# A change to a kernel

A Trainium2 kernel in Tile. Each change is traced through the code before it is run; then its result is given, and at the end why.

## The inputs

From the reference program:

~~~python
D_MODEL = 1024
BATCH = 1
SEQ = 128
DEPTH = 2
DEC_BATCH = 1
DEC_SEQ = 512
PAST_LEN = 128
GRID_W = 64
N_AB = (DEPTH + 1) // 2
N_CD = DEPTH // 2
N_MOD = 9
D_FF = 2816
NORM_EPS = 1e-6
SHORT_CONV = 3
A_HEAD = 64
A_HEADS = 8
A_WIDTH = A_HEADS * A_HEAD
A_DECAY_LORA = 64
A_ICLR_LORA = 64
A_GATE_LORA = 128
A_GN_EPS = 64e-5
A_SPLITS = (A_WIDTH, 2 * A_WIDTH, 3 * A_WIDTH, 3 * A_WIDTH + 2 * A_DECAY_LORA, 3 * A_WIDTH + 2 * A_DECAY_LORA + 2 * A_ICLR_LORA)
A_COLS = A_SPLITS[-1] + A_GATE_LORA
B_HEADS = 4
B_DK = 128
B_DV = 128
B_WIDTH = B_HEADS * B_DV
B_CHUNK = 64
B_COLS = 4 * B_WIDTH + 4 * B_HEADS
AB_COLS = A_COLS + B_COLS
C_HEADS = 8
C_Q_RANK = 384
C_KV_RANK = 256
C_NOPE = 64
C_ROPE = 32
C_V = 64
C_WIDTH = C_HEADS * C_V
C_COLS = C_Q_RANK + C_KV_RANK + C_ROPE
ROPE_BASE = 10000.0
Q_BLOCK = 128
D_WIDTH = 512
D_ORDER = 2
D_BANDS = 16
D_EMB = 1 + 2 * D_BANDS
D_FILTER_HIDDEN = 64
D_DECAY_TARGET = 1e-2
D_FAST_PCT = 0.3
D_SLOW_PCT = 1.5
~~~

The reference program's inputs, by name, type and shape:

~~~text
x_prompt: float32 [1, 128, 1024]
x_sample: float32 [1, 512, 1024]
state_rwkv: float32 [1, 1, 2, 8, 64, 64]
state_gdn: float32 [1, 1, 2, 4, 128, 128]
cache_ckv: float32 [1, 1, 128, 256]
cache_kpe: float32 [1, 1, 128, 32]
c: float32 [1, 1024]
c_ctx: float32 [1024]
w_mod: float32 [2, 1024, 9216]
b_mod: float32 [2, 9216]
norm_ffn1: float32 [2, 1024]
norm_mix: float32 [2, 1024]
norm_ffn2: float32 [2, 1024]
ffn1_w_gu: float32 [2, 1024, 5632]
ffn1_w_down: float32 [2, 2816, 1024]
ffn2_w_gu: float32 [2, 1024, 5632]
ffn2_w_down: float32 [2, 2816, 1024]
w_out: float32 [2, 1024, 1024]
ab_w_in: float32 [1, 1024, 3984]
rwkv_mu: float32 [1, 1920]
rwkv_w0: float32 [1, 2, 512]
rwkv_w_up: float32 [1, 2, 64, 512]
rwkv_a0: float32 [1, 2, 512]
rwkv_a_up: float32 [1, 2, 64, 512]
rwkv_g_up: float32 [1, 128, 512]
rwkv_k_k: float32 [1, 512]
rwkv_k_a: float32 [1, 512]
rwkv_r_k: float32 [1, 8, 64]
rwkv_ln_w: float32 [1, 512]
rwkv_ln_b: float32 [1, 512]
gdn_conv: float32 [1, 3, 1536]
gdn_a_log: float32 [1, 2, 4]
gdn_dt_bias: float32 [1, 2, 4]
gdn_norm: float32 [1, 128]
cd_w_in: float32 [1, 1024, 2208]
mla_q_norm: float32 [1, 384]
mla_w_uq: float32 [1, 384, 768]
mla_kv_norm: float32 [1, 256]
mla_w_ukv: float32 [1, 256, 1024]
hy_conv: float32 [1, 3, 1536]
hy_w1: float32 [1, 33, 64]
hy_b1: float32 [1, 64]
hy_w2: float32 [1, 64, 64]
hy_b2: float32 [1, 64]
hy_w3: float32 [1, 64, 2048]
hy_freq: float32 [1, 2, 64]
hy_bias: float32 [1, 2, 512]
final_norm: float32 [1024]
~~~

## The kernel

This version passes the check below. Parts that the changes do not touch are left out, as marked.

~~~python
import math
import numpy as np
import concourse.bass as bass
import concourse.tile as tile
from concourse import mybir
F32 = mybir.dt.float32
F32R = mybir.dt.float32r
AF = mybir.ActivationFunctionType
ALU = mybir.AluOpType
PSUM = bass.MemoryType.PSUM
DRAM = bass.MemoryType.DRAM
P = 128
# ... lines 13 to 16 left out
H = T // 2
KD = D // P
# ... lines 19 to 21 left out
NG = 5
# ... lines 23 to 26 left out
NSB = 7
# ... lines 28 to 30 left out
HID = ("hidh0", "hidl0", "hidh1", "hidl1")
# ... lines 32 to 34 left out
CH = 64
NCH = T // CH
# ... lines 37 to 41 left out
def _field(name, n, at=[0]):
# ... lines 43 to 51 left out
def _cfield(name, n, at=[0]):
# ... lines 53 to 70 left out
    two = lambda m: np.concatenate([m, m], 0).astype(f)
# ... lines 72 to 90 left out
def _hyena_consts():
# ... lines 92 to 94 left out
    for L, order in ((LP, np.arange(LP)), (LS, _evenodd())):
# ... lines 96 to 98 left out
        lin = np.append(f(1e-4) * (f(1) - step) + f(15) * step, f(15)).astype(f)
        ang = f(2.0 * math.pi / L) * t[:, None] * lin
        feats.append(np.concatenate([tn[:, None], np.cos(ang), -np.sin(ang)], 1).astype(f)[order].T)
        lo, hi = math.log(1e-2) / 1.5, math.log(1e-2) / 0.3
        step = np.arange(511, dtype=f) / f(511)
        deltas = np.abs(np.append(f(lo) * (f(1) - step) + f(hi) * step, f(hi)).astype(f))
        win.append(np.exp(-tn[:, None] * deltas).astype(f)[order])
# ... lines 106 to 127 left out
def _pack(i):
# ... lines 129 to 138 left out
        at, n = COLS[name]
        cols[:, at:at + n] = np.asarray(a).reshape(n, P).T
    def rows(name, a, where):
        at, n = COLS[name]
# ... lines 143 to 166 left out
    gate = np.full(P, -1)
    for s in range(2):
        for d in range(2):
            for hh in range(4):
                gate[64 * s + 32 * d + hh] = base + 2048 + 8 * d + 4 * s + hh
    lst = [gate]
    for hh in range(4):
# ... lines 174 to 218 left out
class K:
    def __init__(self, tc, I, O):
        self.tc, self.nc, self.I, self.O = tc, tc.nc, I, O
# ... lines 222 to 236 left out
    def t(self, pool, shape, tag, dt=F32, bufs=None):
        bufs = self.bufs.setdefault((id(pool), tag), bufs)
        kw = {} if bufs is None else {"bufs": bufs}
        return pool.tile(shape, dt, tag=tag, name=self.name(tag), **kw)
    def mm(self, out, lhsT, rhs, start=True, stop=True):
        self.nc.tensor.matmul(out=out, lhsT=lhsT, rhs=rhs, start=start, stop=stop)
    def ps(self, tag="mm"):
        return self.psum.tile([P, 512], F32, tag=tag, name=self.name("ps"), bufs=self.tags[tag])
    def col(self, name, j=0, rows=slice(None)):
        at, n = COLS[name]
        return self.cols[rows, at + j:at + j + 1]
    def con(self, name):
        at, n = CONST[name]
        return self.const[:, at:at + n]
    def mark(self, what):
        self.marks.append((self.n, what))
    def fetch(self):
        while self.bg and self.steps and len(self.fetched) < (self.mbufs + 1) // 4:
            self.steps -= 1
            key, load, use = self.bg.pop(0)
            self.fetched.append((key, load(), use))
# ... lines 258 to 265 left out
    def settle(self):
        if self.turn is not None:
# ... lines 268 to 277 left out
        nc, I = self.nc, self.I
# ... lines 279 to 304 left out
    def banks(self, **tags):
        if self.psum is not None:
# ... lines 307 to 310 left out
    def open_x(self, src):
        self.xp = self.pool(self.name("xp"), reuse_waits="tile")
        self.x = [self.t(self.xp, [P, KD, H], f"x{c}") for c in range(2)]
        if src is not None:
            self.load_x(src)
        self.np = self.pool(self.name("np"), bufs=2, reuse_waits="tile")
    def load_x(self, src, halves=(0, 1)):
        for c in halves:
# ... lines 319 to 328 left out
    def mod_items(self, l, j):
# ... lines 330 to 333 left out
        at = {}
        def load(k):
            def go():
                out = []
                for kk in (k, k + 1):
                    for c in range(0, D, 2 * W):
                        w = self.t(self.mp, [P, 2 * W], "wmod", bufs=self.mbufs)
                        nc.sync.dma_start(out=w, in_=self.I["wmod"][l, j, kk, :, c:c + 2 * W])
                        out.append(w)
# ... lines 343 to 355 left out
        def fin():
            r = self.t(self.np, [P, H], "nsq")[:, :W]
            nc.scalar.copy(out=r, in_=at["q"][:, :W])
# ... lines 359 to 373 left out
        at, n = COLS[gname]
# ... lines 375 to 379 left out
    def load_split(self, ap, k, m=P, to=None):
        nc = self.nc
        w = self.t(self.wp, [P, KD, P], "wr", bufs=NWR)[:, :k, :m]
        if to is None:
# ... lines 384 to 386 left out
        nc.scalar.copy(out=wh, in_=w)
        nc.vector.tensor_sub(out=wl, in0=w, in1=wh.bitcast(F32))
        return wh, wl
    def split(self, hi, lo, x):
        self.nc.scalar.copy(out=hi, in_=x)
        self.nc.vector.tensor_sub(out=lo, in0=x, in1=hi.bitcast(F32))
    def mm3(self, out, w, x, k, c0=0, n=H, order=None):
        last = 3 * k - 1
        i = 0
        for kk in order or range(k):
            for a, b in ((w[0], x[0]), (w[0], x[1]), (w[1], x[0])):
                self.mm(out, a[:, kk], b[:, kk, c0:c0 + n], start=i == 0, stop=i == last)
                i += 1
    def start_norm(self, l=None, j=None, gname=None, keep=False):
        if not keep:
            self.nacc, self.nr = [None, None], [None, None]
        if l is None:
# ... lines 404 to 416 left out
    def stat_end(self, c, tag="mm"):
# ... lines 418 to 421 left out
        nc.scalar.activation(out=r, in_=q[:, :H], func=AF.Sqrt, scale=1.0 / D, bias=self.eps)
        nc.vector.reciprocal(out=r, in_=r)
    def finish_norm(self, tag="mm", ks=range(KD), raw=None):
        if self.nr[1] is None:
# ... lines 426 to 428 left out
    def modulate(self, c, k, raw=None):
        nc = self.nc
        r = self.nr[c]
        if self.h is None:
            x = self.x[c]
            nc.vector.scalar_tensor_tensor(out=x[:, k], in0=x[:, k], scalar=self.col("fin", k), in1=r, op0=ALU.mult, op1=ALU.mult)
            if k % 2 == 1:
                nc.sync.dma_start(out=self.O["y"][c, :, k - 1:k + 1], in_=x[:, k - 1:k + 1])
            return
        xn = self.t(self.np, [P, H], "nx" if raw is None or k % 2 else "nsq", bufs=None if raw is not None and k % 2 == 0 else NX)
# ... lines 439 to 441 left out
        for cond, a, b in self.spans(c):
            A, B = self.nA[:, cond, k:k + 1], self.nB[:, cond, k:k + 1]
            nc.vector.scalar_tensor_tensor(out=xn[:, a:b], in0=self.x[c][:, k, a:b], scalar=A, in1=r[:, a:b], op0=ALU.mult, op1=ALU.mult)
            if raw:
                nc.scalar.activation(out=raw[k // (KD // 2)][:, k % (KD // 2), a:b], in_=xn[:, a:b], func=AF.Identity, bias=B)
                continue
            nc.scalar.activation(out=xn[:, a:b], in_=xn[:, a:b], func=AF.Identity, bias=B)
        if raw is None:
            nc.scalar.copy(out=hi, in_=xn)
            (nc.vector if c else nc.gpsimd).tensor_tensor(out=lo, in0=xn, in1=hi.bitcast(F32), op=ALU.subtract)
    def residual(self, q, c, d, gate):
        for cond, a, b in self.spans(c):
            self.nc.vector.scalar_tensor_tensor(out=self.x[c][:, d, a:b], in0=q[:, a:b], scalar=gate[:, cond, d:d + 1],
                                                in1=self.x[c][:, d, a:b], op0=ALU.mult, op1=ALU.add)
    def branch(self, weight, x, n, gate, nxt, keep, order=None):
# ... lines 457 to 462 left out
        if nk:
            room = [self.t(pool, [P, KD, H] if cols is None else cols, g, F32R) for g in tags]
            flat = [r.rearrange("p a b -> p (a b)") for r in room]
        for c in range(2):
# ... lines 467 to 469 left out
            for i, d in enumerate(ds):
# ... lines 471 to 479 left out
                self.residual(q, c, d, gate)
# ... lines 481 to 486 left out
        if self.h is None:
            self.finish_norm()
    def quarters(self, fp, room):
# ... lines 490 to 494 left out
        part = [self.t(fp, [P, K2, H], f"b{i}", F32R) for i in range(6)]
        for r, k in ((r0a, top), (r0b, bot)):
            nc.gpsimd.tensor_tensor(out=r, in0=hi0[:, k].bitcast(F32), in1=lo0[:, k].bitcast(F32), op=ALU.add)
        def split(to, r):
            hi = nc.scalar.copy(out=to[0], in_=r)
            lo = v.tensor_sub(out=to[1], in0=r, in1=to[0].bitcast(F32))
            return to, hi, lo
        B = {"11": (hi0[:, top], lo0[:, top]), "21": (hi0[:, bot], lo0[:, bot])}
        self.finish_norm(ks=range(K2), raw=(r1a, r1b))
        hi1, lo1 = self.h[1]
        after = lambda i: self.tc.issue_after(i.ins)
# ... lines 506 to 508 left out
        B["t1"], hi, lo = split(part[:2], r0a)
        with after(hi), after(lo):
# ... lines 511 to 513 left out
            B["t2"], hi, lo = split(part[2:4], r0a)
        with after(hi), after(lo):
            B["t3"], hi, lo = split(part[4:], r1a)
        with after(hi), after(lo):
            B["t4"], hi, lo = split((hi1[:, top], lo1[:, top]), r0b)
            B["22"], hi, lo = split((hi1[:, bot], lo1[:, bot]), r1b)
        return B
    def ffn(self, l, w, nxt):
# ... lines 522 to 525 left out
        gate = self.mods[l, 3 * j + 2]
# ... lines 527 to 538 left out
        def parts(*raws):
            wh, wl = (self.t(self.wp, [P, KD, P], g, F32R) for g in ("wh", "wl"))
            at = 0
            for r, eng in raws:
                n = r.shape[1]
                hi, lo = wh[:, at:at + n], wl[:, at:at + n]
                nc.scalar.copy(out=hi, in_=r)
# ... lines 546 to 553 left out
        def first(f):
# ... lines 555 to 557 left out
            nc.scalar.copy(out=p1, in_=q)
# ... lines 559 to 561 left out
        def strip(f, B, put):
            V, G = nc.vector, nc.gpsimd
            g, a11, a12 = load(f, 0)
            _, a21, a22 = load(f, 1)
            S = [self.t(fp, [P, n, P], f"S{i}") for i, n in enumerate((K2, KD, K2))]
            s1, s2, s3, s4 = S[0], S[1][:, :K2], S[1][:, K2:], S[2]
# ... lines 568 to 577 left out
            (s1, a22), (s2, s3), (s4,) = parts((s1, G), (a22, V)), parts((S[1], V)), parts((s4, G))
            u3, c = (self.t(self.np, [P, H], g, bufs=b) for g, b in (("nsq", None), ("nx", NX)))
            if f not in early:
                p1 = product(a11, B["11"])
                nc.scalar.copy(out=u, in_=p1)
                add(g0, product(a12, B["21"]), u)
            nc.scalar.activation(out=g0, in_=g0, func=AF.Silu)
            p5 = product(s1, B["t1"])
            add(u, product(s2, B["t2"]), u)
            add(u3, product(s3, B["t3"]), u)
            add(c, p5, u3)
            add(u, p5, u)
            add(u3, product(a22, B["t4"]), u3)
            V.tensor_mul(out=u3, in0=u3, in1=g0)
            put(0, u3)
            add(u, product(s4, B["22"]), u)
# ... lines 594 to 596 left out
        for gi, (fa, fb) in enumerate(FGROUPS):
            n = fb - fa
            if gi == 0:
                for f in range(NE):
                    first(f)
                    if f == 0:
                        B = self.quarters(fp, lambda: [self.t(fp, [P, NG, H], g) for g in HID])
            hid = [self.t(fp, [P, NG, H], g, F32R) for g in HID]
            hid = [hid[:2], hid[2:]]
            for f in range(fa, fb):
                strip(f, B, lambda c, s: self.split(hid[c][0][:, f - fa], hid[c][1][:, f - fa], s))
# ... lines 608 to 614 left out
            for d in range(KD):
                ww = self.load_split(wd[d, :, fa:fb], n)
                for c in range(2):
                    q = self.ps()
                    self.mm3(q[:, :H], ww, hid[c], n)
                    self.residual(q, c, d, gate)
# ... lines 621 to 625 left out
        self.branch(lambda d: wd[d, :, fa:fb], hid, n, gate, nxt, (self.hp, ("hh", "hl"), None, KD * H // (n * P)))
        self.flush()
        self.close(fp)
    def padded(self, q, pp):
        nc = self.nc
        nc.scalar.copy(out=pp[:, 1:1 + LP], in_=q[0][:, :LP])
        nc.scalar.copy(out=pp[:, 2 + LP:2 + H], in_=q[0][:, LP:H])
        nc.scalar.copy(out=pp[:, 2 + H:2 + T], in_=q[1][:, :H])
    def pads(self, pool, n):
        out = []
        for i in range(n):
# ... lines 637 to 639 left out
            out.append(pp)
# ... lines 641 to 657 left out
    def rsqrt_cols(self, pool, src, eps, tag="t", scale=1.0):
        nc = self.nc
        r = self.t(pool, [P, T], tag)
        for c in range(2):
            nc.scalar.activation(out=r[:, c * H:c * H + H], in_=src[c][:, :H], func=AF.Sqrt, scale=scale, bias=eps)
        nc.vector.reciprocal(out=r, in_=r)
        return r
    def both(self, lhsT, rhs, tag="mx"):
# ... lines 666 to 674 left out
    def spread(self, r, wide, tag):
        n = T // P
        self.nc.scalar.copy(out=wide.rearrange("p (c t) -> p c t", t=CH), in_=r.unsqueeze(2).broadcast_to([P, 2 * n, CH]))
        for a in range(0, n, 4):
# ... lines 679 to 682 left out
            yield slice(P * a, P * b), q[:, :P * (b - a)]
    def invert_blocks(self, eng, L, X, j0, tmp):
        n = 32
        np_, nj = X.shape[:2]
        for s in range(j0, n - 1):
# ... lines 688 to 690 left out
            eng.tensor_tensor(out=tm, in0=L[s // 16][:, s % 16, t].unsqueeze(1).broadcast_to([np_, a, b]),
                              in1=X[:, :a, s].unsqueeze(2).broadcast_to([np_, a, b]), op=ALU.mult)
            eng.tensor_tensor(out=X[:, :a, t], in0=X[:, :a, t], in1=tm, op=ALU.subtract)
# ... lines 694 to 699 left out
    def in_proj0(self, h, first):
        nc, I = self.nc, self.I
# ... lines 702 to 705 left out
        at, n = COLS["mu"]
# ... lines 707 to 710 left out
        def gate():
            q = self.strip(I["abg"][0], h)
            o = self.t(ip, [P, T], "o", bufs=2)
            for c in range(2):
                nc.scalar.copy(out=o[:, c * H:c * H + H], in_=q[c][:, :H])
# ... lines 716 to 730 left out
        def shift(i, mi, func=None):
            q = first[i] if i < 2 else self.strip(I["abr"][i], h)
# ... lines 733 to 737 left out
            for a, b, g in ((0, LP, 0), (LP, T, 1)):
                nc.scalar.activation(out=o[:, a:b], in_=p[:, a + 1 + g:b + 1 + g], func=AF.Copy, scale=omu[:, mi:mi + 1])
                nc.vector.scalar_tensor_tensor(out=o[:, a:b], in0=nb[:, a + g:b + g], scalar=hmu[:, mi:mi + 1],
                                               in1=o[:, a:b], op0=ALU.mult, op1=ALU.add)
            if func is not None:
# ... lines 743 to 753 left out
        gate()
# ... lines 755 to 760 left out
    def conv3(self, p, w, out):
        nc = self.nc
        for a, b, g in ((0, LP, 0), (LP, T, 1)):
            o = out[:, a:b]
            a, b = a + g, b + g
            nc.scalar.activation(out=o, in_=p[:, a + 1:b + 1], func=AF.Copy, scale=w[1])
            nc.vector.scalar_tensor_tensor(out=o, in0=p[:, a:b], scalar=w[0], in1=o, op0=ALU.mult, op1=ALU.add)
            nc.vector.scalar_tensor_tensor(out=o, in0=p[:, a + 2:b + 2], scalar=w[2], in1=o, op0=ALU.mult, op1=ALU.add)
    def mixers0(self, h):
        nc, I = self.nc, self.I
        self.banks(mm=4, ma=3, mt=1)
        self.mark("in0")
        first = self.early([I["abr"][0], I["abr"][1]], h, "mt")
# ... lines 774 to 776 left out
        rest = self.in_proj0(h, first)
# ... lines 778 to 809 left out
        self.banks(ma=2, mt=1, mj=1, mc=2, mg=2)
# ... lines 811 to 814 left out
        for i in range(NZ):
            z = self.t(self.rt, [P, 2, 2, P], f"Z{i}"), self.t(self.rt, [P, 2, P], f"B{i}")
            for a in z:
                nc.gpsimd.memset(a, 0.0)
            self.zeroed.append(z)
        self.halves, self.zi2 = [[[self.t(self.rt, [P, P], f"h{i}{j}{k}") for k in range(3)] for j in range(2)] for i in range(2)], 0
        for a in [a for i in self.halves for j in i for a in j]:
            nc.gpsimd.memset(a, 0.0)
        self.tc.swap_default_side()
        sets.append(self.pool("set2", bufs=1, reuse_waits="tile"))
        self.tc.swap_default_side()
        run = {}
        def advance(now, n):
# ... lines 828 to 831 left out
            while left:
                for i in list(left):
                    self.mark(f"C{i}")
                    r = next(run[i], False)
                    if r is not None:
                        left[i] -= 1
                        if r is False or not left[i]:
# ... lines 839 to 867 left out
        at, n = COLS["k_a"]
# ... lines 869 to 872 left out
    def rwkv_prep(self, hp, xp):
        nc, I, ra = self.nc, self.I, self.ar
# ... lines 875 to 883 left out
        nc.scalar.activation(out=sq, in_=k, func=AF.Square, scale=kc)
# ... lines 885 to 898 left out
        L = self.t(xp, [P, 2 * NCH, CH], "L")
        eG = self.t(xp, [P, 2, NCH], "eG")
        sa = []
        for d in range(2):
# ... lines 903 to 909 left out
            sa.append((sig, a))
        PQ, ks = [], []
        for d in range(2):
            pt, qt = sa[d]
            rd = (lambda x: ch(x)) if d == 0 else (lambda x: ch(x)[:, :, ::-1])
            G = self.w()
            nc.vector.tensor_tensor_scan(out=G, data0=self.reset, data1=pt, initial=0.0, op0=ALU.mult, op1=ALU.add)
            nc.gpsimd.tensor_tensor(out=pt, in0=G, in1=pt, op=ALU.subtract)
            nc.scalar.activation(out=pt, in_=pt, func=AF.Exp, scale=-KAPPA)
# ... lines 919 to 921 left out
            nc.scalar.activation(out=rt, in_=G, func=AF.Exp, scale=-KAPPA)
# ... lines 923 to 925 left out
            nc.scalar.activation(out=G, in_=G, func=AF.Exp, scale=KAPPA)
            kd = self.t(ra, [P, T], "kd", bufs=2)
            nc.scalar.activation(out=kd, in_=qt, func=AF.Identity, scale=self.col("k_a", hp), bias=self.oka[:, hp:hp + 1])
# ... lines 929 to 932 left out
            PQ.append((ch(pt), ch(qt)))
            ks.append((kd, G))
# ... lines 935 to 939 left out
        def late():
# ... lines 941 to 943 left out
            for c0 in range(0, NCH, n):
                qs = [self.ps("ma"), self.ps("ma")]
                for i in range(n):
                    for d in range(2):
                        for hh, q in enumerate(qs):
                            hr = slice(64 * hh, 64 * hh + 64)
                            self.mm(q[64 * d:64 * d + 64, CH * i:CH * i + CH], PQ[d][1][hr, c0 + i], PQ[d][0][hr, c0 + i])
                for hh, q in enumerate(qs):
                    g = NCH * hh + c0
# ... lines 953 to 963 left out
    def inverses(self, R, G):
        nc, ra = self.nc, self.ar
        NP = NCH // 2
        RL, LT = R["L"], G["LT"]
# ... lines 968 to 974 left out
        for b in range(2):
            for u in range(2):
                nc.sync.dma_start(out=rv(dr[0])[b, u], in_=RL[quad(1 - u, b), :, cb(b)])
                for e in range(2):
                    nc.sync.dma_start(out=gv(dr[0], e)[b, u], in_=LT[quad(u, b), e, :, cb(b)])
        iv = lambda shape: self.t(ra, shape, "iv", bufs=4)
        L = [iv([nb, 16, 32]) for _ in range(2)]
# ... lines 982 to 990 left out
        for j0, nj, eng in ((0, NPOOL, nc.gpsimd), (NPOOL, 32 - NPOOL, nc.vector)):
            X = self.t(ra, [nb, nj, 32], f"X{j0}")
            flat = X.rearrange("p a b -> p (a b)")
            nc.gpsimd.memset(flat, 0.0)
            nc.gpsimd.memset(flat[:, j0::33], 1.0)
            self.invert_blocks(eng, L, X, j0, self.t(ra, [nb, 192], "inv", bufs=2))
            nc.sync.dma_start(out=dr[1][:, j0:j0 + nj], in_=X)
            xs.append((X, j0, eng))
        for i in range(2):
            xt = iv([nb, 16, 32])
            for X, j0, eng in xs:
                eng.tensor_copy(out=xt[:, :, j0:j0 + X.shape[1]], in_=X.rearrange("p s t -> p t s")[:, 16 * i:16 * i + 16])
            nc.sync.dma_start(out=dr[2][:, 16 * i:16 * i + 16], in_=xt)
        yield
        rn = iv([P, 2 * NCH, 32])
        gn = self.t(ra, [P, NP, 32], "gn")
        for b in range(2):
            for u in range(2):
                nc.sync.dma_start(out=RL[quad(1 - u, b), :, cb(b)], in_=rv(dr[1])[b, u])
                for e in range(2):
                    nc.sync.dma_start(out=LT[quad(u, b), e, :, cb(b)], in_=gv(dr[2 - e], e)[b, u])
# ... lines 1012 to 1018 left out
        for d in range(2):
# ... lines 1020 to 1023 left out
            for u in range(2):
                hi = quad(u, 1)
                nc.scalar.activation(out=zr[hi, NCH * d:NCH * d + NCH], in_=qv(qr[d], hi, NCH), func=AF.Copy, scale=-1.0)
        for c in range(NP):
            for e in range(2):
                for z in range(2):
                    lo, hi = quad(z, 1 - e), quad(z, e)
                    self.mm(qv(qg, hi, NP)[:, c], LT[lo, e, c, cb(e)], gn[lo, c])
        nc.scalar.activation(out=zg, in_=qv(qg, slice(None), NP), func=AF.Copy, scale=-1.0)
# ... lines 1033 to 1040 left out
        for c in range(NP):
            for e in range(2):
                for z in range(2):
                    lo, hi = quad(z, 1 - e), quad(z, e)
                    self.mm(qv(qg, lo, NP, 32 * NP)[:, c], zg[hi, c], LT[hi, e, c, cb(e)])
        for e in range(2):
            for z in range(2):
                lo = quad(z, 1 - e)
                nc.vector.tensor_copy(out=LT[lo, e, :, cb(e)], in_=qv(qg, lo, NP, 32 * NP))
        yield
    def chunks(self, i, R, G, ys):
        nc, I, rt = self.nc, self.I, self.rt
        S = [None, self.t(rt, [P, 2, CH], "S", bufs=NSB)]
        nc.sync.dma_start(out=S[1], in_=I["srw"][:, i].rearrange("d p v -> p d v"))
# ... lines 1055 to 1058 left out
        G["O"] = self.t(G["gp"], [P, NCH // 2, P], "O")
        for s in range(NCH - PCH):
            sets = [[(W, 1, self.gdn_step(G, PCH + s, NCH - 1 - s, W[1], s < (NCH - PCH) // 2)),
                     (S, 1, self.rwkv_step(R, y, PCH + s, NCH - 1 - s, S[1], s < (NCH - PCH) // 2))]]
            if s < PCH:
                sets.append([(W, 0, self.gdn_step(G, s, PCH - 1 - s, W[0], s < PCH // 2)),
                             (S, 0, self.rwkv_step(R, y, s, PCH - 1 - s, S[0], s < PCH // 2))])
            for runs in sets:
                while runs:
                    for run in list(runs):
                        to, j, steps = run
                        r = next(steps, False)
                        if r is False:
                            runs.remove(run)
                        elif r is not None:
                            to[j] = r
                    yield
            if s == PCH - 1:
                nc.sync.dma_start(out=self.O["s_rwkv"][:, i].rearrange("d p v -> p d v"), in_=S[0])
                for d in range(2):
                    nc.sync.dma_start(out=self.O["s_gdn"][d, i], in_=W[0][d])
            yield True
    def rwkv_step(self, X, ys, c0, c1, S, first):
        nc, rt = self.nc, self.rt
        ZD, XD, XT, eG = [X[n] for n in ("ZD", "XD", "L", "eG")]
        ident = self.con("ident")
        pair = slice(c0, NCH + c1 + 1, NCH + c1 - c0)
        hrs = [slice(64 * hh, 64 * hh + 64) for hh in range(2)]
        dc = [(0, c0), (1, c1)]
        XV = self.t(rt, [P, 2, P + CH], "XV", bufs=NXV)
        nc.sync.dma_start(out=XV, in_=XD[:, pair])
        XS, VS = XV[:, :, :P], XV[:, :, P:]
        Z, B = self.zeroed[self.zi % len(self.zeroed)]
        self.zi += 1
        for hh, hr in enumerate(hrs):
            nc.sync.dma_start(out=Z[hr, :, hh], in_=ZD[hr, pair])
        at, _ = CONST["rmask"]
        mask = self.const[:, at:at + P].unsqueeze(1).broadcast_to([P, 4, P])
        AT = self.t(rt, [P, 2, 2, P], "AT", bufs=3)
        q = self.ps("mj")
        for d, c in dc:
            self.mm(q[:, 2 * P * d:2 * P * d + 2 * P], XS[:, d], Z[:, d].rearrange("p h t -> p (h t)"))
        nc.vector.tensor_tensor(out=AT.rearrange("p d h t -> p (d h) t"), in0=q.rearrange("p (e t) -> p e t", e=4), in1=mask, op=ALU.mult)
        E = self.t(rt, [P, 2, P], "E", bufs=3)
        q = self.ps("mj")
        for d, c in dc:
            nc.tensor.transpose(out=q[:, P * d:P * d + P], in_=XS[:, d], identity=ident)
        nc.scalar.copy(out=E, in_=q[:, :2 * P].rearrange("p (d m) -> p d m", d=2))
        VU = self.t(rt, [P, 2, P], "VU", bufs=3)
        rows = [(d, c, hrs[d], hrs[1 - d]) for d, c in dc]
        for d, hr in enumerate(hrs):
            self.mm(q[hr, 2 * P:3 * P], VS[:, d], ident)
        for d, c, r, u in rows:
            nc.scalar.copy(out=VU[r, d], in_=q[r, 2 * P:3 * P])
        yield
        q = self.ps("mc")
        turns = [(hh, hr) + row for hh, hr in enumerate(hrs) for row in rows]
        for a in range(0, 4, 2):
            for hh, hr, d, c, r, u in turns[a:a + 2]:
# ... lines 1118 to 1124 stand in the diff
        q = self.ps("mc")
        for hh, hr, d, c, r, u in turns:
            self.mm(q[u, hr], XT[:, NCH * hh + c], B[:, d, hr])
        for d, c, r, u in rows:
            nc.scalar.activation(out=VU[u, d], in_=q[u, :P], func=AF.Copy, scale=-1.0)
        S2 = self.t(rt, [P, 2, CH], "S", bufs=NSB)
        for d, c in dc:
            yield
            q = self.ps("mc")
            for hr in hrs:
                self.mm(q[hr, :CH], E[:, d, hr], VU[:, d, hr])
            e = eG[:, d, c:c + 1]
            if S is None:
                nc.vector.tensor_scalar(out=S2[:, d], in0=q[:, :CH], scalar1=e, scalar2=None, op0=ALU.mult)
            else:
                Se = self.t(rt, [P, CH], "Se", bufs=4)
                nc.scalar.activation(out=Se, in_=S[:, d], func=AF.Copy, scale=e)
                nc.vector.scalar_tensor_tensor(out=S2[:, d], in0=q[:, :CH], scalar=e, in1=Se, op0=ALU.mult, op1=ALU.add)
        yield
        q = self.ps("mc")
        for d, c in dc:
            outs = [(q[hr, CH * d:CH * d + CH], hh, hr) for hh, hr in enumerate(hrs)]
            if S is not None:
                for o, hh, hr in outs:
                    self.mm(o, S[:, d], Z[:, d, hh, CH:], stop=False)
            for o, hh, hr in outs:
                self.mm(o, VU[:, d, hr], AT[:, d, hh, CH:], start=S is None)
        for d, c in dc:
            to, x = ys[:, CH * c:CH * c + CH], q[:, CH * d:CH * d + CH]
            x = x if d == 0 else x[:, ::-1]
            if first:
                nc.scalar.copy(out=to, in_=x)
            else:
                nc.vector.tensor_tensor(out=to, in0=to, in1=x, op=ALU.add)
        yield S2
    def rwkv_tail(self, hp, ys, X):
# ... lines 1161 to 1169 left out
        nc.scalar.activation(out=n2, in_=self.head_sums(sq, "mt"), func=AF.Sqrt, scale=1.0 / CH, bias=self.geps)
# ... lines 1171 to 1173 left out
        nc.scalar.activation(out=ys, in_=ys, func=AF.Identity, scale=self.col("ln_w", hp), bias=self.col("ln_b", hp))
        b2 = self.t(self.rt, [P, T], "tt", bufs=3)
        nc.sync.dma_start(out=b2, in_=X["b2"])
# ... lines 1177 to 1186 left out
    def gdn_gates(self):
        nc, gp = self.nc, self.ar
        NP = NCH // 2
# ... lines 1190 to 1199 left out
        nc.scalar.activation(out=sp, in_=sp, func=AF.Exp, scale=-1.0)
        one = self.t(gp, [P, 1], "one")
# ... lines 1202 to 1209 left out
        T_ = lambda n, k=8: self.t(gp, [P, NP, k], n)
# ... lines 1211 to 1223 left out
        eGl = self.t(gp, [P, 8, NCH], "eGl")
# ... lines 1225 to 1228 left out
        nc.sync.dma_start(out=eGl, in_=gl.rearrange("d h c -> (d h) c").unsqueeze(0).broadcast_to([P, 8, NCH]))
        eG, ko, nG, sG = T_("eGt"), T_("ko"), T_("nG"), T_("sG")
        for z in range(2):
            rr = slice(64 * z, 64 * z + 64)
            for d in range(2):
                nc.vector.tensor_tensor(out=ko[rr, :, 4 * d:4 * d + 4], in0=eGl[rr, 4 * d:4 * d + 4, z::2].rearrange("p h c -> p c h"),
                                        in1=gt[rr, :, 4 * d:4 * d + 4], op=ALU.subtract)
        nc.scalar.activation(out=ko, in_=ko, func=AF.Exp)
        nc.scalar.activation(out=eGl, in_=eGl, func=AF.Exp)
        nc.scalar.activation(out=eG, in_=gt, func=AF.Exp)
        nc.vector.tensor_scalar(out=nG, in0=eG, scalar1=-1.0, scalar2=None, op0=ALU.mult)
        for z in range(2):
            nc.vector.tensor_copy(out=sG[64 - 64 * z:128 - 64 * z], in_=eG[64 * z:64 * z + 64])
        bS, kS = [self.t(gp, [P, NCH, 4], n) for n in ("bS", "kS")]
        self.by_step(bS, bt[:, :, 0:4], bt[:, :, 4:8])
        self.by_step(kS, ko[:, :, 0:4], ko[:, :, 4:8])
        self.gate = dict(gt=gt, bt=bt, eGl=eGl, nG=nG, sG=sG, bS=bS, kS=kS)
    def by_step(self, out, fw, bw):
        nc = self.nc
        NP = NCH // 2
# ... lines 1249 to 1253 left out
    def gdn_prep(self, hh, gp):
        nc, ra, gate = self.nc, self.ar, self.gate
        ident, ones = self.con("ident"), self.con("ones")
        NP = NCH // 2
        KQ = self.t(gp, [P, NCH, 2, CH], "KQ")
        v, k = self.gw(), self.gw()
        src = lambda j: self.pd[16 + 4 * hh + j]
        for z in range(2):
            for j in range(2):
                nc.sync.dma_start(out=KQ[:, z::2, z if j else 1 - z], in_=src(j).rearrange("p (c z t) -> z p c t", z=2, t=CH)[z])
# ... lines 1264 to 1266 left out
        Vt, Kt = self.t(gp, [P, NP, P], "Vt"), self.t(gp, [P, NP, P], "Kt")
        turn = lambda q, i, x: nc.tensor.transpose(out=q[:, P * i:P * i + P], in_=x, identity=ident)
        flat = KQ.rearrange("p c a t -> p (c a t)")
        for g, m in ((0, 4), (4, 1)):
            for j in range(2):
# ... lines 1272 to 1275 left out
                if j:
                    nc.scalar.copy(out=Kt[:, g:g + m], in_=q[:, :m * P].rearrange("p (c m) -> p c m", c=m))
# ... lines 1278 to 1284 left out
        nc.scalar.activation(out=rq0, in_=rs[:, :NP], func=AF.Sqrt, scale=1.0 / P)
# ... lines 1286 to 1289 left out
        bS, kS = self.t(gp, [P, NCH], "bSh"), self.t(gp, [P, NCH], "kSh")
        for d in range(2):
            nc.gpsimd.tensor_tensor(out=bk[:, 1 - d], in0=gate["bt"][:, :, 4 * d + hh], in1=rk, op=ALU.mult)
        rS = self.t(gp, [P, NCH], "rS")
        self.by_step(rS, rk, rk)
        nc.gpsimd.tensor_tensor(out=bS, in0=rS, in1=gate["bS"][:, :, hh], op=ALU.mult)
        nc.gpsimd.tensor_tensor(out=kS, in0=bS, in1=gate["kS"][:, :, hh], op=ALU.mult)
        for g, m in ((0, 4), (4, 1)):
# ... lines 1298 to 1301 left out
            nc.vector.tensor_tensor(out=Vt[:, g:g + m], in0=qv, in1=nk[:, g:g + m].unsqueeze(2).broadcast_to([P, m, P]), op=ALU.mult)
        kkq = self.gw([P, 2, NP, CH])
        kk, kq = kkq[:, 0], kkq[:, 1]
        at, _ = CONST["offd"]
        offd = self.const[:, at:at + CH].unsqueeze(1)
        for g, m in ((0, 4), (4, 1)):
            q = self.ps("mt")
            for i in range(2 * m):
                z = i % 2
                rhs = KQ[:, 2 * g + i] if z == 0 else KQ[:, 2 * g + i, ::-1]
                self.mm(q[64 * z:64 * z + 64, P * (i // 2):P * (i // 2) + P], KQ[:, 2 * g + i, z], rhs)
            qv = q[:, :m * P].rearrange("p (c j t) -> p c j t", c=m, j=2)
            nc.vector.tensor_tensor(out=kk[:, g:g + m], in0=qv[:, :, 0], in1=offd.broadcast_to([P, m, CH]), op=ALU.mult)
            nc.scalar.copy(out=kq[:, g:g + m], in_=qv[:, :, 1])
        Gb = self.gw([P, 2, NP, CH])
        for z in range(2):
            for d in range(2):
                nc.sync.dma_start(out=Gb[64 * z:64 * z + 64, 1 - d], in_=self.gd[d, hh, :, z].unsqueeze(0).broadcast_to([64, NP, CH]))
        at, _ = CONST["gneg"]
        gm = self.gw([P, 2, NP, CH])
        for d in range(2):
            for c in range(NP):
                nc.vector.scalar_tensor_tensor(out=gm[:, 1 - d, c], in0=Gb[:, 1 - d, c], scalar=gate["gt"][:, c, 4 * d + hh:4 * d + hh + 1],
                                               in1=self.const[:, at + CH * d:at + CH * d + CH], op0=ALU.subtract, op1=ALU.min)
        nc.scalar.activation(out=gm, in_=gm, func=AF.Exp)
        AQ, LT = self.t(gp, [P, 2, NP, CH], "AQ"), self.t(gp, [P, 2, NP, CH], "LT")
        kb = self.gw([P, 2, NP, CH])
        b2 = lambda x: x.unsqueeze(1).broadcast_to([P, 2, NP, CH])
        for e in range(2):
            nc.gpsimd.tensor_tensor(out=kb[:, e], in0=kk, in1=bk[:, e].unsqueeze(2).broadcast_to([P, NP, CH]), op=ALU.mult)
        nc.vector.tensor_tensor(out=LT, in0=kb, in1=gm, op=ALU.mult)
        nc.vector.tensor_tensor(out=AQ, in0=gm, in1=b2(kq), op=ALU.mult)
        return dict(KQ=KQ, Vt=Vt, Kt=Kt, AQ=AQ, LT=LT, gp=gp, rq=rq, bS=bS, kS=kS, hh=hh)
    def gdn_step(self, X, c0, c1, S, first):
        nc, rt, gate = self.nc, self.rt, self.gate
        KQ, Vt, Kt, AQ, LT, O = [X[n] for n in ("KQ", "Vt", "Kt", "AQ", "LT", "O")]
        hh = X["hh"]
        half = lambda z: slice(64 * z, 64 * z + 64)
        dcs = [(d, c, c // 2, half(c % 2), half(1 - c % 2), 4 * d + hh) for d, c in ((0, c0), (1, c1))]
        have = S[0] is not None
# ... lines 1342 to 1389 stand in the diff
        NP = NCH // 2
        o, rq = X["O"], X["rq"]
        sq = self.t(self.rt, [P, NP, P], "tt", bufs=3)
        ss = self.t(self.rt, [P, NP], "gss", bufs=2)
        for c in range(NP):
            nc.scalar.activation(out=sq[:, c], in_=o[:, c], func=AF.Square, accum_out=ss[:, c:c + 1])
        for _ in range(2):
            nc.gpsimd.tensor_tensor(out=ss, in0=ss, in1=rq, op=ALU.mult)
        nc.scalar.activation(out=ss, in_=ss, func=AF.Sqrt, scale=1.0 / P, bias=self.eps)
        nc.vector.reciprocal(out=ss, in_=ss)
        nc.gpsimd.tensor_tensor(out=ss, in0=ss, in1=rq, op=ALU.mult)
        nc.vector.tensor_tensor(out=o, in0=o, in1=ss.unsqueeze(2).broadcast_to([P, NP, P]), op=ALU.mult)
        z = self.t(self.rt, [P, T], "tt", bufs=3)
        nc.sync.dma_start(out=z, in_=self.pd[19 + 4 * hh])
        for g, m in ((0, 4), (4, 1)):
            q = self.ps("mt")
            for i in range(m):
                nc.tensor.transpose(out=q[:, P * i:P * i + P], in_=o[:, g + i], identity=self.con("ident"))
            qv = q[:, :m * P].rearrange("p (c z t) -> p c z t", c=m, z=2)
            zv = z[:, P * g:P * g + P * m].rearrange("p (c z t) -> p c z t", c=m, z=2)
            for par in range(2):
                nc.vector.scalar_tensor_tensor(out=zv[:, :, par], in0=qv[:, :, 1 - par], scalar=self.col("gnorm"),
                                               in1=zv[:, :, par], op0=ALU.mult, op1=ALU.mult)
        (nc.gpsimd if hh == 3 else nc.sync).dma_start(out=self.mixd[4 + hh], in_=z)
    def small_split(self, pool, ap, k):
        w = self.t(pool, [P, 3, P], "wr")[:, :k]
        out = [self.t(pool, [P, 3, P], g, F32R, bufs=2)[:, :k] for g in ("wh", "wl")]
        self.nc.sync.dma_start(out=w, in_=ap)
        self.split(*out, w)
        return out
    def latents(self, h, first):
        nc, I = self.nc, self.I
# ... lines 1422 to 1429 left out
        def latent(strips, n, gname, put):
            xs = []
            acc = self.t(ap, [P, T], "acc", bufs=2)
            for j in range(n):
                q = first[j] if strips else self.strip(I["cdm"][j], h)
# ... lines 1435 to 1443 left out
                xs.append(x)
            rn = self.rsqrt_cols(ap, self.both(ones, acc), self.eps, scale=1.0 / (P * n))
# ... lines 1446 to 1454 left out
        nc.sync.dma_start(out=self.O["ckv"].rearrange("k p t -> p k t"), in_=ckv[:, :, :LP])
# ... lines 1456 to 1459 left out
        nc.scalar.copy(out=kpe, in_=q[0][:32, :LP])
        nc.sync.dma_start(out=self.O["kpe"], in_=kpe)
# ... lines 1462 to 1472 left out
        for kt in range(TK // P):
# ... lines 1474 to 1480 left out
            nc.scalar.copy(out=V[:, kt], in_=q)
        self.close(ap)
    def heads(self, ap):
        nc, I = self.nc, self.I
# ... lines 1485 to 1487 left out
        scale = 96.0 ** -0.5
        kt, qt, om, PT, S = {}, {}, {}, {}, {}
        def project(hh):
            if hh % 2 == 0:
# ... lines 1492 to 1495 left out
                for c in range(2):
                    q = self.ps()
                    self.mm3(q[:, :TK // 2], wk, (ch, cl), 2, c * (TK // 2), TK // 2)
                    for e in range(2):
                        nc.scalar.copy(out=kt[hh + e][:64, c * (TK // 2):(c + 1) * (TK // 2)], in_=q[64 * e:64 * e + 64, :TK // 2])
# ... lines 1501 to 1503 left out
            for c in range(2):
# ... lines 1505 to 1507 left out
                nc.scalar.copy(out=o[:64, cs], in_=q[:64, :H])
# ... lines 1509 to 1511 left out
        def softmax(hh, qi):
# ... lines 1513 to 1517 left out
            for i, (k0, n) in enumerate(keys):
                self.mm(ss[i][:, :n], qt[hh][:96, P * qi:P * qi + P], kt[hh][:96, k0:k0 + n])
                nc.vector.tensor_reduce(out=mx[:, i:i + 1], in_=ss[i][:, :n], axis=mybir.AxisListType.X, op=ALU.max)
            if len(keys) > 1:
                nc.vector.tensor_tensor(out=mx[:, :1], in0=mx[:, :1], in1=mx[:, 1:], op=ALU.max)
            nc.vector.tensor_scalar(out=mx[:, :1], in0=mx[:, :1], scalar1=-scale, scalar2=None, op0=ALU.mult)
            pr = S[hh, qi] = self.t(ap, [P, 2 * H], "pr", bufs=2)
            for i, (k0, n) in enumerate(keys):
                nc.scalar.activation(out=pr[:, i * H:i * H + n], in_=ss[i][:, :n], func=AF.Exp, scale=scale, bias=mx[:, :1],
# ... lines 1527 to 1531 left out
        def values(hh, qi):
            e = hh % 2
            rows = slice(64 * e, 64 * e + 64)
            pr = S.pop((hh, qi))
            if qi == 0:
# ... lines 1537 to 1542 left out
                nc.scalar.copy(out=pt, in_=q[:, :P])
                q = self.ps("tr")
                self.mm(q[rows, :P], V[:, 0, 64 * hh:64 * hh + 64], pt)
                nc.scalar.copy(out=om[hh // 2][rows, :P], in_=q[rows, :P])
# ... lines 1547 to 1553 left out
            if qi == 4 and e == 1:
# ... lines 1555 to 1558 left out
                nc.scalar.copy(out=om[hh // 2][:, P:], in_=q)
# ... lines 1560 to 1563 left out
        for i, (hh, qi) in enumerate(units):
# ... lines 1565 to 1569 left out
            if qi == 4:
                yield
    def filters(self):
        nc, I = self.nc, self.I
# ... lines 1574 to 1590 left out
        for i in range(2):
# ... lines 1592 to 1609 left out
            if i == 0:
                yield
                load2("hw3")
                load("win")
        yield
# ... lines 1615 to 1617 left out
        for o in range(2):
# ... lines 1619 to 1622 left out
            for ts in ((0, 3), (1, 4), (2,)):
# ... lines 1624 to 1628 left out
                for t in ts:
                    for d in range(2):
                        nc.vector.tensor_tensor(out=hpm[d][:, t], in0=q[t, d], in1=W["win"][:, t], op=ALU.mult)
                    if t < 2:
# ... lines 1633 to 1635 left out
                        nc.scalar.copy(out=b, in_=a)
                yield
            bias = hb[:, o]
            for cs in range(2):
# ... lines 1640 to 1644 left out
                else:
                    nc.scalar.copy(out=g, in_=q)
                nc.sync.dma_start(out=self.hd[o, 0, cs], in_=g)
                for j in range(2):
# ... lines 1649 to 1655 left out
                    else:
                        nc.scalar.copy(out=e, in_=qe)
# ... lines 1658 to 1665 left out
                    yield
        self.close(fp)
    def hyena_in(self, h, pool):
        nc, I = self.nc, self.I
# ... lines 1670 to 1672 left out
        at, n = COLS["hconv"]
        for i in range(12):
# ... lines 1675 to 1680 left out
            else:
                dst = (zt, xt)[i // 4]
                for g, n in ((0, 4), (4, 1)):
# ... lines 1684 to 1692 left out
                    nc.scalar.copy(out=dst[:, g:g + n, P * (i % 4):P * (i % 4) + P], in_=q[:, :P * n].rearrange("p (t c) -> p t c", t=n))
            yield
    def hyena(self, hp):
        nc, I = self.nc, self.I
# ... lines 1697 to 1713 left out
        def filt(o, g):
            out = []
            for cs in range(2):
                t = B_("H", 4)
                nc.sync.dma_start(out=t, in_=self.hd[o, g, cs])
                out.append(t)
            return out
        for o in range(2):
# ... lines 1722 to 1725 left out
            yield
            Y = []
            for j in range(2):
                EO = {}
                for cs in range(2):
# ... lines 1731 to 1735 left out
                    nc.scalar.copy(out=e, in_=qe)
# ... lines 1737 to 1750 left out
                Y.append(r)
                yield
# ... lines 1753 to 1788 left out
    def dump(self, name):
        if name in self.O:
            for c in range(2):
                self.nc.sync.dma_start(out=self.O[name][c], in_=self.x[c])
    def mods_now(self, l, js, beside=(), x=None):
# ... lines 1794 to 1798 left out
        for i, j in enumerate(js):
# ... lines 1800 to 1805 left out
            if x is not None:
# ... lines 1807 to 1813 left out
    def out_proj(self, l, nxt):
# ... lines 1815 to 1818 left out
        for c in range(2):
# ... lines 1820 to 1825 left out
            mix.append((hi, lo))
# ... lines 1827 to 1832 left out
        self.banks(mm=4, mx=4)
# ... lines 1834 to 1839 left out
        self.banks(mm=8)
# ... lines 1841 to 1856 left out
    def mixers1(self, h):
        self.banks(mm=4, mx=4)
        self.mark("mla")
        first = self.early([self.I["cdm"][3], self.I["cdm"][4]], h, "mx")
        self.l1 = self.pool("l1", bufs=1, reuse_waits="tile")
        self.latents(h, first)
        self.banks(mm=2, sc=4, tr=2)
# ... lines 1864 to 1904 left out
def kernel(**inputs):
# ... lines 1906 to 1909 left out
    I, O = {}, {}
    for n, a in arrays.items():
        I[n] = nc.dram_tensor(f"in_{n}_dram", a.shape, mybir.dt.from_np(a.dtype), kind="ExternalInput").ap()
    for n, shape in OUTS.items():
        O[n] = nc.dram_tensor(f"out_{n}_dram", shape, F32, kind="ExternalOutput").ap()
    with tile.TileContext(nc, schedule_with_timeline_sim=True) as tc:
        K(tc, I, O).run()
    r = _run(nc, [{f"in_{n}_dram": a for n, a in arrays.items()}], core_ids=[0])
    return _unpack({n: r.results[0][f"out_{n}_dram"] for n in OUTS})
~~~

## The check

Each version is built for the chip and then run in the instruction-level simulator with its race detector on. The run must end, and the outputs must be finite and agree with the reference within bounds. A version can fail by a data race, a semaphore race, a deadlock, NaN or inf, wrong values, a read of memory that it has not written, or a refusal by the build. The simulator fills memory that was never written with NaN and refuses most reads of bytes that still belong to an earlier tile. Tile gives a tile its slot at its first write; tiles of one tag take their slots in the order in which the code first writes them, while other ready work may be reordered; a deadlock over slots is found when the kernel is built.

## Change 1, to the kernel above

~~~diff
--- before.py
+++ after.py
@@ -1118,7 +1118,7 @@
                 self.mm(q[r, hr], AT[r, d, hh, :CH], VU[r, d, hr], stop=S is None)
             if S is not None:
                 for hh, hr, d, c, r, u in turns[a:a + 2]:
-                    self.mm(q[r, hr], Z[:, d, hh, :CH], S[:, d], start=False)
+                    self.mm(q[r, hr], Z[hr, d, hh, :CH], S[hr, d], start=False)
         for d, c, r, u in rows:
             (nc.vector.tensor_copy, nc.scalar.copy)[d](out=B[r, d], in_=q[r, :P])
         yield
@@ -1342,48 +1342,54 @@
         self.zi2 += 1
         mine = self.halves[self.zi2 % 2]
         halves = lambda c: mine[c % 2]
+        q = self.ps("mg")
+        qd = [q[:, :P], q[:, P:2 * P]]
+        qx = q[:, 2 * P:3 * P]
         if have:
             for d, c, cp, r, o, dh in dcs:
                 yield
-                qd = self.ps("mg")[:, :P]
-                self.mm(qd, KQ[:, c].rearrange("p a t -> p (a t)"), S[d])
-                B = halves(c)[0]
-                nc.vector.scalar_tensor_tensor(out=B[r], in0=qd[r], scalar=gate["nG"][r, cp, dh:dh + 1], in1=Vt[r, cp], op0=ALU.mult, op1=ALU.add)
+                self.mm(qd[d], KQ[:, c].rearrange("p a t -> p (a t)"), S[d])
+                nc.vector.scalar_tensor_tensor(out=halves(c)[0][r], in0=qd[d][r], scalar=gate["nG"][r, cp, dh:dh + 1], in1=Vt[r, cp],
+                                               op0=ALU.mult, op1=ALU.add)
+        yield
+        for d, c, cp, r, o, dh in dcs:
+            if have:
+                self.mm(qx[r], LT[:, 1 - d, cp], halves(c)[0])
+            else:
+                self.mm(qx[r], LT[r, 1 - d, cp], Vt[r, cp])
+        for d, c, cp, r, o, dh in dcs:
+            if d == 0:
+                nc.vector.tensor_scalar(out=halves(c)[2][r], in0=qx[r], scalar1=X["kS"][r, c0:c0 + 1], scalar2=None, op0=ALU.mult)
+            else:
+                nc.scalar.activation(out=halves(c)[2][r], in_=qx[r], func=AF.Copy, scale=X["kS"][r, c0:c0 + 1])
+        for d, c, cp, r, o, dh in dcs:
+            nc.scalar.activation(out=halves(c)[1][r], in_=qx[r], func=AF.Copy, scale=X["bS"][r, c0:c0 + 1])
+        if have:
+            for d, c, cp, r, o, dh in dcs:
                 if first:
-                    nc.scalar.activation(out=O[o, cp], in_=qd[o], func=AF.Copy, scale=gate["sG"][o, cp, dh:dh + 1])
+                    nc.scalar.activation(out=O[o, cp], in_=qd[d][o], func=AF.Copy, scale=gate["sG"][o, cp, dh:dh + 1])
                 else:
-                    nc.vector.scalar_tensor_tensor(out=O[o, cp], in0=qd[o], scalar=gate["sG"][o, cp, dh:dh + 1], in1=O[o, cp],
+                    nc.vector.scalar_tensor_tensor(out=O[o, cp], in0=qd[d][o], scalar=gate["sG"][o, cp, dh:dh + 1], in1=O[o, cp],
                                                    op0=ALU.mult, op1=ALU.add)
         yield
         q = self.ps("mg")
-        for d, c, cp, r, o, dh in dcs:
-            if have:
-                self.mm(q[r, :P], LT[:, 1 - d, cp], halves(c)[0])
-            else:
-                self.mm(q[r, :P], LT[r, 1 - d, cp], Vt[r, cp])
-        for d, c, cp, r, o, dh in dcs:
-            if d == 0:
-                nc.vector.tensor_scalar(out=halves(c)[2][r], in0=q[r, :P], scalar1=X["kS"][r, c0:c0 + 1], scalar2=None, op0=ALU.mult)
-            else:
-                nc.scalar.activation(out=halves(c)[2][r], in_=q[r, :P], func=AF.Copy, scale=X["kS"][r, c0:c0 + 1])
-        for d, c, cp, r, o, dh in dcs:
-            nc.scalar.activation(out=halves(c)[1][r], in_=q[r, :P], func=AF.Copy, scale=X["bS"][r, c0:c0 + 1])
         out = []
         for d, c, cp, r, o, dh in dcs:
-            yield
-            q = self.ps("mg")
-            self.mm(q[:, :P], Kt[:, cp], halves(c)[2])
+            self.mm(q[:, P * d:P * d + P], Kt[:, cp], halves(c)[2])
             S2 = self.t(rt, [P, P], "W", bufs=12)
             if have:
-                nc.vector.scalar_tensor_tensor(out=S2, in0=S[d], scalar=gate["eGl"][:, dh, c:c + 1], in1=q[:, :P], op0=ALU.mult, op1=ALU.add)
+                nc.vector.scalar_tensor_tensor(out=S2, in0=S[d], scalar=gate["eGl"][:, dh, c:c + 1], in1=q[:, P * d:P * d + P], op0=ALU.mult, op1=ALU.add)
             else:
-                nc.vector.tensor_copy(out=S2, in_=q[:, :P])
-            self.mm(q[o, P:2 * P], AQ[:, 1 - d, cp], halves(c)[1])
+                nc.vector.tensor_copy(out=S2, in_=q[:, P * d:P * d + P])
+            out.append(S2)
+        yield
+        for d, c, cp, r, o, dh in dcs:
+            self.mm(q[o, 2 * P:3 * P], AQ[:, 1 - d, cp], halves(c)[1])
+        for d, c, cp, r, o, dh in dcs:
             if first and not have:
-                nc.scalar.copy(out=O[o, cp], in_=q[o, P:2 * P])
+                nc.scalar.copy(out=O[o, cp], in_=q[o, 2 * P:3 * P])
             else:
-                nc.vector.tensor_tensor(out=O[o, cp], in0=O[o, cp], in1=q[o, P:2 * P], op=ALU.add)
-            out.append(S2)
+                nc.vector.tensor_tensor(out=O[o, cp], in0=O[o, cp], in1=q[o, 2 * P:3 * P], op=ALU.add)
         yield out
     def gdn_tail(self, hh, X):
         nc = self.nc
~~~

### Trace

1. The hunks.
- Hunk 1, `rwkv_step`: the accumulating matmul takes `Z[hr, d, hh, :CH]` and `S[hr, d]` in place of all 128 partitions. It touches the `"mc"` tile `q[r, hr]` and the PE row tile.
- Hunk 2, `gdn_step`: one `"mg"` tile now holds `qd[0]`, `qd[1]` and `qx` and is taken before the first `yield`; the `O` update from `qd` moves behind the `qx` reads; a second `"mg"` tile holds both `Kt` products and both `AQ` products and spans one `yield`. The tag has `mg=2` banks.

2. Hunk 1, values and shapes. `Z` is zeroed by `nc.gpsimd.memset(a, 0.0)` and filled only by `dma_start(out=Z[hr, :, hh], in_=ZD[hr, pair])`. So `Z[:, d, hh]` is zero outside `hr`, and dropping those rows drops only zero terms. The operands are lhsT [64, 64] and rhs [64, 64], both starting at partition `64*hh`, with output `q[r, hr]` of [64, 64]. The sum itself is the same as before.

3. Hunk 1, row tiles. `rows` gives `r = hrs[d]`, and `turns` is (hh0,d0), (hh0,d1), (hh1,d0), (hh1,d1). With `S` present, trip `a=0` issues into one bank:
- M1: `AT[0:64]`, row tile 0, output partitions 0-63, columns 0:64, start.
- M2: `AT[64:128]`, row tile 64, partitions 64-127, columns 0:64, start.
- M3: `Z[0:64]`, row tile 0, partitions 0-63, columns 0:64, accumulate.
- M4: `Z[0:64]`, row tile 0, partitions 64-127, columns 0:64, accumulate.

Trip `a=2`, columns 64:128:
- M5: row tile 0, partitions 0-63, start.
- M6: row tile 64, partitions 64-127, start.
- M7: `Z[64:128]`, row tile 64, partitions 0-63, accumulate.
- M8: row tile 64, partitions 64-127, accumulate.

4. Do two row tiles now write one bank and quadrant? Before the change the K=64 matmuls paired row tile 0 only with quadrants 0-1 and row tile 64 only with quadrants 2-3, and M3, M4, M7, M8 used the full array. After it, M2 (row tile 64) and M4 (row tile 0) both write partitions 64-127, columns 0:64. M4 (row tile 0) and M6 (row tile 64) share quadrants 2-3, and M5 (row tile 0) and M7 (row tile 64) share partitions 0-63, columns 64:128. The Trainium skill, "PSUM — Partial Sum Buffer", states that two TensorE writes from different row tiles of one tiling mode into one bank and quadrant raise the collision error, and that software must synchronise them. All eight matmuls are now 64 by 64 tiles, one tiling mode.

5. What orders M2 against M4? Tile gives two TensorE instructions on one bank queue order only, and that does not cover different row tiles. The Trainium skill, "TensorE: Matmul & The Clock Gate", says matmuls start and end in program order but those on distinct row groups run concurrently, a few nanoseconds apart. No read by another engine lies between them: the copies `out=B[r, d], in_=q[r, :P]` come after M8. M4 needs `Z` and `S`, which M3 has already waited for in part, and no printed line ties it to the completion of M2. M3 is only one 64-column matmul between them. The two writes to one bank and quadrant are unordered: a PSUM bank conflict.

6. When is it met? `chunks` starts `self.rwkv_step(R, y, PCH + s, NCH - 1 - s, S[1], ...)` at `s=0` with `S[1]` loaded from `I["srw"]`, so `S is not None` on the first step of the first pair. Every later step with a state repeats it. The written bits stay sound: M3 and M4 accumulate before M5 and M6 clear the bank's bits.

7. Hunk 2, slots. `NP` is 5 by the groups `(0, 4), (4, 1)`, so `NCH` is 10. The loop `for runs in sets: while runs:` finishes one set before the next, so one `chunks` generator has one `gdn_step` open. That step uses tile A (`qd`, `qx`), whose last reads are the `O` updates, and then tile B. Could interleaved generators starve the two slots? The lines of `advance` that decide how many `chunks` run side by side are left out. With two, the first-write order is A1, A2, B1, B2: B1 waits for the release of A1 or A2, whose readers depend on their own chains, on `halves` and on `O` from earlier steps. Without `have`, tile A is first written by the `qx` matmuls. The printed lines show no cycle.

8. Hunk 2, tile A contents. `qd[0]` is columns 0:128, `qd[1]` 128:256, `qx` 256:384, inside 512. Each matmul has `start=True`, which clears bits only, so `qd[0]` keeps its data for the late `O` update. `qd[d][o]` is read only under `if have`, where `self.mm(qd[d], ...)` wrote all 128 partitions. Chunks `c0` and `c1` sum to an odd number if `PCH` is 2: (2,9), (5,6), (9,2) and (0,1), (1,0); `PCH` itself is not printed. Opposite parity gives the two directions disjoint `r`, so `qx[r]` covers both halves.

9. Hunk 2, row tiles. With `have`, `LT[:, 1 - d, cp]` uses 128 rows. Without it, `LT[r, ...]` writes `qx[r]`, so row tile 0 meets quadrants 0-1 and row tile 64 meets quadrants 2-3, in an otherwise unwritten tile. In tile B `Kt[:, cp]` and `AQ[:, 1 - d, cp]` both contract over 128 rows. No two row tiles share a quadrant here.

10. Hunk 2, cross-engine use of one bank. VectorE reads `qd[0][r]` while PE is due to write `qd[1]`, and ScalarE and VectorE both read `qx` and `qd`. These are pairs of different engines within one tile, which Tile serialises by bank. Each VectorE instruction has one PSUM tensor input, and the SBUF input of each starts on the same partitions as before.

11. Order of `O` updates. For each `O[o, cp]`, the `first` write by `activation(out=O[o, cp], in_=qd[d][o], ...)` still precedes the `AQ` add within the step. At `s=3`, chunks 5 and 6 have `cp` 2 and 3; at the prompt step chunks 0 and 1 share `cp` 0 with opposite `o`. Without `have`, `if first and not have` copies. `q[o, 2 * P:3 * P]` is written for both `o` before either read. The `halves` are written at `[r]` before the `Kt` and `AQ` matmuls, and their other rows hold the memset zeros. The count of `"W"` tiles per step stays two.

12. Weighing. Hunk 2 closes on values, coverage and legality, with slot pressure on `"mg"` resting partly on unprinted driver lines; a deadlock there would be found at build time, but the printed lines give no cycle. Hunk 1 is arithmetically equal yet places matmuls of row tiles 0 and 64 on the same bank and quadrants with only queue order between them, on every schedule, from the first step with a state. The forecast is a PSUM bank conflict reported as a data race.

Verdict before the run: it fails with a data race (chance of passing: 17 in 100).

### Result

The version failed with a data race.

~~~text
PsumBankConflict: PSUM bank conflict (core 0): PE WRITE(ps_1602_9388) and the earlier PE WRITE(ps_1602_9388) both use PSUM bank 3, partitions 64-95, and nothing orders them: the earlier instruction is PE instruction #5154 and engine PE is only synchronized with PE instructions through #5151. PSUM collision: two Tensor Engine matmuls from different row tiles (stationary operands at SBUF partitions 64 and 0, tiling mode 64x64) write the same PSUM bank quadrant (partitions 64-127 and 64-127) without ordering. The PE array runs different row tiles of one tiling mode concurrently; on trn2 this is NRT error 1004 (PSUM_COLLISION) at 4 or more fp32 columns per matmul and silently wrong sums at 1-2 columns.
Prior Instruction I-9390 :  PE Matmult wait:S[Activation_49]>=708 out=[dt.float32@ps_1602_9388_set+32768:[[512, 64], [1, 64]]] in=[dt.float32@VU_1601_9381_set+16512:[[256, 64], [1, 64]], dt.float32@AT_1597_9371_set+33024:[[512, 64], [1, 64]]] start_tensor_calc=True stop_tensor_calc=False tile_size=(64, 64) tile_position=(64, 64) 
Current Instruction I-9392 :  PE Matmult out=[dt.float32@ps_1602_9388_set+32768:[[512, 64], [1, 64]]] in=[dt.float32@S_1590_9358_set+64:[[128, 64], [1, 64]], dt.float32@Z0_1570_9315_set+256:[[512, 64], [1, 64]]] start_tensor_calc=False stop_tensor_calc=True tile_size=(64, 64) tile_position=(0, 64) 
~~~

## Trying a fix

Steps 4 and 5 found it: I-9390, position (64, 64), is M2 and I-9392, position (0, 64), is M4, both in `ps_1602_9388`, bank 3. A repair must keep the narrow form only where `hh == d`; elsewhere the full contraction returns, M4 and M7.

~~~diff
--- before.py
+++ after.py
@@ -1119,5 +1119,6 @@
             if S is not None:
                 for hh, hr, d, c, r, u in turns[a:a + 2]:
-                    self.mm(q[r, hr], Z[hr, d, hh, :CH], S[hr, d], start=False)
+                    k = hr if hh == d else slice(None)
+                    self.mm(q[r, hr], Z[k, d, hh, :CH], S[k, d], start=False)
         for d, c, r, u in rows:
             (nc.vector.tensor_copy, nc.scalar.copy)[d](out=B[r, d], in_=q[r, :P])
~~~

Every 64-row matmul into partitions 0-63 of this bank now uses row tile 0, and every one into 64-127 uses row tile 64. M4 and M7 are the full-array form that passed before. The zero rows of `Z` leave the sums unchanged. The second hunk stays; its `mg` slots got past the build, and its values, hidden so far by the conflict, are the main remaining risk. Chance of passing: 88 in 100.

The patched version passed the check.

The pass confirms the cure: only M3 and M8 stay narrow, so 64-row tiles 0 and 64 share no quadrant of this tile. It gives up the narrowing of M4 and M7. "A repair must" is too strong: the original 128-row form of M3, M4, M7 and M8 also keeps the 64-row tiles 0 and 64 on separate quadrants. "the full-array form" is loose to the point of false: with `:CH` these take 128 rows but 64 columns. The second hunk passed with the first, not alone; the patched version was not run on a chip.

## Why change 1 failed

The Trainium skill, "PSUM — Partial Sum Buffer", has the rule: different row tiles of one tiling mode must not write one bank and quadrant unordered. In the original, `Z[:, d, hh, :CH]` and `S[:, d]` contracted over 128 partitions, so only the `AT` matmuls were 64-row, each row tile on its own quadrants. A chip could report a collision if the two overlap: these write 64 columns, and the page measures error 1004 from 4 up.

The trace in hindsight. Steps 4 and 5 decided it. One clause of step 4 is wrong: before the change M3, M4, M7 and M8 took all 128 rows but, with `:CH`, only 64 columns, so not the full array; the step's conclusion does not rest on it. The other pairs named, M4 with M6 and M5 with M7, were not run to a report; the patched version has neither as two row tiles of one mode. Step 7 rested on the left-out lines of `advance`, and steps 8 and 11 on an unprinted `PCH` taken as 2. The patched version keeps the `gdn_step` hunk unchanged, which settles both doubts for the build and the simulator: no slot deadlock on `"mg"`, and right values from the two directions' `qx[r]`.

To carry over. When a change narrows a matmul's contraction from 128 partitions to a slice of them, list the row tile and output partitions of every matmul into that PSUM tile, and check that no two row tiles of the same tiling mode write one bank and quadrant with only queue order between them.
